# A change to a kernel

A Trainium2 kernel in Tile. Each change is traced through the code before it is run; then its result is given, and at the end why.

## The inputs

From the reference program:

~~~python
D_MODEL = 1024
BATCH = 1
SEQ = 512
DEPTH = 2
N_MIXERS = 4
RMS_EPS = 1e-6
LN_EPS = 1e-5
NEG_INF = -1e30
BIG = 1e9
D_FF = -(-8 * D_MODEL // (3 * 256)) * 256
CONV_WIDTH = 31
NSA_HEAD_DIM = 64
NSA_HEADS = D_MODEL // NSA_HEAD_DIM
NSA_KV_GROUPS = 4
NSA_CMP_BLOCK = 32
NSA_CMP_STRIDE = 16
NSA_SLC_BLOCK = 64
NSA_TOP_N = 16
NSA_LOCAL_BLOCKS = 2
NSA_WINDOW = 512
NSA_Q_CHUNK = 32
NSA_PROJ = NSA_HEADS * NSA_HEAD_DIM + 6 * NSA_KV_GROUPS * NSA_HEAD_DIM + 3 * NSA_HEADS
ROPE_THETA = 500000.0
ROPE_DIMS = NSA_HEAD_DIM // 4
S5_GROUP = 16
S5_STATE = 64
S5_N_GROUPS = D_MODEL // S5_GROUP
POOL_WINDOWS = (2, 4, 8, 16)
POOL_GROUP = D_MODEL // len(POOL_WINDOWS)
kernel_name = 'hybrid_conv_nsa_s5_pool_trunk'
~~~

The reference program's inputs, by name, type and shape:

~~~text
x: float32 [1, 512, 1024]
positions: int32 [512]
norm_mix: float32 [2, 1024]
norm_ffn: float32 [2, 1024]
ffn_w_in: float32 [2, 1024, 5632]
ffn_w_out: float32 [2, 2816, 1024]
conv_w_in: float32 [1, 1024, 2048]
conv_b_in: float32 [1, 2048]
conv_w_dw: float32 [1, 31, 1024]
conv_b_dw: float32 [1, 1024]
conv_ln_g: float32 [1, 1024]
conv_ln_b: float32 [1, 1024]
conv_w_out: float32 [1, 1024, 1024]
nsa_w_in: float32 [1, 1024, 2608]
nsa_q_gain: float32 [1, 64]
nsa_k_gain: float32 [1, 3, 64]
nsa_cmp_pos: float32 [1, 2, 32, 64]
nsa_cmp_w1: float32 [1, 2, 2048, 64]
nsa_cmp_b1: float32 [1, 2, 64]
nsa_cmp_w2: float32 [1, 2, 64, 64]
nsa_w_out: float32 [1, 1024, 1024]
s5_lam_re: float32 [0, 64, 64]
s5_lam_im: float32 [0, 64, 64]
s5_log_step: float32 [0, 64]
s5_b_re: float32 [0, 64, 64, 16]
s5_b_im: float32 [0, 64, 64, 16]
s5_c_re: float32 [0, 64, 16, 64]
s5_c_im: float32 [0, 64, 16, 64]
s5_d: float32 [0, 1024]
s5_w_glu: float32 [0, 1024, 2048]
s5_b_glu: float32 [0, 2048]
pool_w: float32 [0, 4, 256, 256]
pool_scale: float32 [0, 1024]
~~~

## The kernel

This version passes the check below. Parts that the changes do not touch are left out, as marked.

~~~python
import math
from contextlib import ExitStack
import numpy as np
import concourse.bass as bass
import concourse.tile as tile
from concourse import mybir
from concourse._compat import with_exitstack
F32 = mybir.dt.float32
F32R = mybir.dt.float32r
BF16 = mybir.dt.bfloat16
I32 = mybir.dt.int32
AF = mybir.ActivationFunctionType
ALU = mybir.AluOpType
AX = mybir.AxisListType
PSUM = bass.MemoryType.PSUM
P = 128
T = 512
D = 1024
NK = 8
FF = 2816
NF = 22
DH = 64
TAPS = 31
NCMP = 31
NEG = -1e30
RMS_EPS = 1e-6
LN_EPS = 1e-5
SCALE = DH ** -0.5
V_NM0, V_NF0, V_NM1, V_NF1 = 0, 8, 16, 24
V_BA, V_BG, V_BDW, V_LNG, V_LNB = 32, 40, 48, 56, 64
V_QG, V_KG, V_CB = 72, 73, 76
V_INVF, V_SGN = 78, 79
NVEC = 80
C_ID = 0
C_CADD = 128
C_CMUL = C_CADD + 256
NCST = C_CMUL + 128
N_MASK = 0
N_VM = 128
N_SEL = N_VM + 256
N_ST = N_SEL + 64
N_E = N_ST + 12
NNSA = N_E + 768
DVE_CONV = (0, 2, 3)
POOL_CONV = (1,)
PE_CONV = (4, 5, 6, 7)
SHARED = {2: 9, 3: 13}
SHIFTED = (3,)
TAPS_AT = {2: (4, 3), 3: (4, 3), 4: (4, 3), 5: (4, 3), 6: (4, 3), 7: (4, 3)}
LN_ORDER = (0, 1, 2, 3)
BAND_BUFS = 3
SPLIT = {7: 2}
EH = 2
CONV_AT = {4: ("s", "d3"), 6: ("n0",), 7: ("n1", "c4"),
           8: ("w", "c5", "c6", "p", "m0", "m1", "g0", "g1", "n2", "n3", "c7", "m2", "m3", "t", "g2", "g3")}
NLN = len(LN_ORDER)
PH_B = 48
NPH = PH_B + 8 * len(PE_CONV)
WARM0 = 10
WARMS = {"t": 2, "r": 5}
SUM_V = (0, 3)
QV_ORDER = (0, 1, 2, 3, 4, 5, 6, 7, 8, 9)
VW = (304, 256)
NSA_HOOKS = ("", "", "a", "b", "", "", "", "lc")
Q_MID = {0: ("oa", "kz"), 1: ("ob",), 2: ("k0", "k1", "cm", "kr"), 4: ("s2", "qz", "m", "v3"), 5: ("qr",),
         6: ("s3", "v4"), 7: ("n1", "s4", "v5")}
Q_END = {0: ("ka",), 1: ("kc",), 2: ("k2", "k3", "v2"), 3: ("k4", "k5"), 4: ("qa",), 5: ("qc", "o"), 6: ("n0",),
         7: ("p", "p0")}
VHOOKS = (((("s5", "p1"), "z1", (), ("zr", "z2")), ("p4", (), (), ()),
           ("z3", "p5", ("n2", "p6"), ("n3", "p2", "p3", "p7"))),
          (((), (), "S0", "S1"), ("S2", "S3", ("S4", "p8"), "S5"), ((), "S6", "S7", ())))
EVAC_V = ((1, 3), (1, 3))
STK_P = (0,)
ATT = {
    "PE": "f11:2 f01:2 a S00 S01 S03 b C:2 S02 c S12 f00:1 O2:2 O0:2 O1:2 O3:2 S13 S11 S10 f2:1 d f10:1",
    "DVE": "a R13:1 r02:1 R11:1 R10:1 b Ef10:2 L:3 R00 R01 r12:1 Ef01:2 R03 R02 r10:1 c R12 d r00",
    "ACT": "X02:1 Ef00:2 H:3 a Ef2:2 X13:1 X12:1 Ef11:2 b X00 X10:1 X11:1 X01 c X03 d",
    "POOL": "W02:1 a b W12:1 c W10:1 d W00",
}
W_AT = (14, 16)
# ... lines 81 to 92 stand in the diff
UC = NO * P
QU = QCOLS // UC
OUT_SEQ = (1, 4, 2, 3, 5, 6, 7)
OUT_RAW = {1: 0, 4: 1, 7: 3}
OUT_SUMS = ((2, 3, (2,)), (3, 3, (2, 0)), (5, 3, (2, 0, 1)), (6, 0, (2,)))
OUT_NEW = tuple(z[0] for z in OUT_SUMS)
PLAIN = [[(m, f) for m, a, b in z for f in range(a, b)] for z in (
    ((0, 0, 4), (1, 0, 4)), ((2, 0, 4), (0, 4, 6), (1, 4, 6)), ((2, 4, 6), (3, 0, 6)), ((4, 0, 6), (5, 0, 2)),
    ((5, 2, 6), (6, 0, 4)), ((6, 4, 6), (7, 0, 6)))]
PLAIN_AT = {(4, 1): 3, (3, 0): 4, (5, 1): 5}
PAIRS = [range(i, min(i + 2, NO)) for i in range(0, NO, 2)]
def _two_pi_pieces():
    rest, out = 2.0 * math.pi, []
    for _ in range(4):
        e = math.floor(math.log2(rest))
        q = 2.0 ** (e - 4)
        piece = math.floor(rest / q) * q
        out.append(piece)
        rest -= piece
    out.append(float(np.float32(rest)))
    return out
@with_exitstack
def trunk(ctx: ExitStack, tc: tile.TileContext, A, out):
    nc = tc.nc
    cst = ctx.enter_context(tc.tile_pool(name="cst", bufs=1))
    xp = ctx.enter_context(tc.tile_pool(name="xp", bufs=1))
    wp = ctx.enter_context(tc.tile_pool(name="wp", bufs=3))
    tp = ctx.enter_context(tc.tile_pool(name="tp", bufs=2))
    hx = [ExitStack()]
    hps = [hx[0].enter_context(tc.tile_pool(name="hp", bufs=1, reuse_waits="tile"))]
    cnt = [0]
    def nm(s):
        cnt[0] += 1
        return f"{s}_{cnt[0]}"
    units = []
    def add(name, i, cols):
        units.append((A[name][i], cols))
    for i in range(4):
        add("cw_s", i, 512)
    for i in range(14):
        add("cw_in", i, 1024)
    for i in range(4):
        add("cw_os", i, 1024)
    for i in range(4):
        add("cw_o", i, 1024)
    def quarter(l, q, u):
        return A["fw_q"][l * 4 + q][:, UC * u:UC * u + UC], UC
    def add_ffn(l):
        for i in range(4):
            add("fw_s", l * 4 + i, 1024)
        n = 2 * (NREG - 2) + NST
        for i in range(n):
            add("fw_in", l * n + i, 1024)
        for i in range(3):
            add("fw_p", l * len(PLAIN) + i, 1024)
        for z in OUT_SEQ:
            for u in range(QU):
                if z in OUT_RAW:
                    units.append(quarter(l, OUT_RAW[z], u))
                if (z, u) in PLAIN_AT:
                    add("fw_p", l * len(PLAIN) + PLAIN_AT[z, u], 1024)
    add_ffn(0)
    for i in range(4):
        add("nw_s", i, 1024)
    for i in range(4):
        add("nw_k", i, 1024)
    for z in QV_ORDER:
        if z < 8:
            add("nw_q", z, 1024)
        else:
            w = VW[z - 8]
            add(f"nw_v{z - 8}a", 0, 3 * w)
            add(f"nw_v{z - 8}a", 1, 3 * w)
            add(f"nw_v{z - 8}b", 0, 2 * w)
    for i in range(8):
        add("nw_o", i, 1024)
    add_ffn(1)
    raws, raw_dma, split, los = {}, {}, {}, set()
    pin = {}
    def after(a, b):
# ... lines 173 to 186 left out
        t = wp.tile([P, 1024], F32, tag="wr", name=f"wr{i}")
# ... lines 188 to 222 left out
    x = [xp.tile([P, T], F32, tag=f"x{m}", name=f"x{m}") for m in range(NK)]
    for m in range(NK):
# ... lines 225 to 230 left out
    wdw = cb.tile([P, NK * TAPS], F32, name="wdw")
# ... lines 232 to 245 left out
        held(nc.tensor.matmul(ps, wh, xh, start=first, stop=False))
        held(nc.tensor.matmul(ps, wh, xl, start=False, stop=False))
        held(nc.tensor.matmul(ps, wl, xh, start=False, stop=last))
# ... lines 249 to 268 left out
    hh, hl = [None] * NK, [None] * NK
# ... lines 270 to 276 left out
        sq = acc if m == 0 else tp.tile([P, T], F32, tag="sq", name=nm("sq"))
# ... lines 278 to 287 left out
        return tp.tile([P, T], F32, tag="acc", name=nm("acc"), bufs=1)
# ... lines 289 to 305 left out
    def proj_start(pool, tag, xh, xl, hooks=None, pre=None, low_last=False):
# ... lines 307 to 310 left out
        for i in range(4):
            wh, wl = next_w()
            for k2 in range(2):
                k = 2 * i + k2
                if pre and k + 1 < NK:
                    pre(k + 1)
                for m in range(4):
                    c = slice(k2 * T + m * P, k2 * T + (m + 1) * P)
                    if low_last:
                        first, last = k == 0, k == NK - 1
# ... lines 321 to 329 left out
                    mm3(pss[m], wh[:, c], wl[:, c], xh[k], xl[k], k == 0, k == NK - 1)
# ... lines 331 to 337 left out
    def proj_tile(pool, tag, xh=None, xl=None, mid=None, fixed=False):
# ... lines 339 to 341 left out
        for k in range(NK):
            c = slice(k * P, (k + 1) * P)
            if fixed:
# ... lines 345 to 347 left out
                kept(nc.tensor.matmul(ps, wl[:, c], xh[k], start=False, stop=k == NK - 1))
            else:
                mm3(ps, wh[:, c], wl[:, c], xh[k], xl[k], k == 0, k == NK - 1)
# ... lines 351 to 375 left out
    def conv_module():
        acc = new_acc()
        with ExitStack() as cx:
# ... lines 379 to 385 left out
            u = [cp.tile([P, 32 + T], F32, tag=f"u{i}", name=f"u{i}") for i in range(NK)]
            for i in range(NK):
                nc.gpsimd.memset(u[i][:, :32], 0.0)
            vch = [t[:, 32:] for t in u]
            vt = [None] * NK
# ... lines 391 to 397 left out
            for k in range(NK):
# ... lines 399 to 403 left out
                for m in range(2):
                    c = slice(k % 2 * 256 + m * P, k % 2 * 256 + (m + 1) * P)
                    mm3(pend[m], wh[:, c], wl[:, c], hh[k], hl[k], k == 0, k == NK - 1)
                sum_x(k, acc, nc.vector, k in SUM_V)
            held = ct.tile([P, 1], F32, name="held", bufs=1)
            tc.keep_in_program_order(nc.gpsimd.tensor_copy(held, hl[NK - 1][:, :1]))
# ... lines 410 to 614 left out
            def at(i):
                for z in CONV_AT.get(i, ()):
                    if z == "s":
                        ln_shift(LN_ORDER[0])
                    elif z == "p":
                        some_taps(len(taps))
                    elif z[0] == "d":
                        conv_on_v(int(z[1:]))
                    elif z == "t":
                        ln_tok()
                    elif z == "w":
                        sh["w"] = pc.tile([P, T], F32, tag="pc", name="warm")
                    elif z[0] == "n":
                        sh[z] = ln_stat(LN_ORDER[int(z[1:])])
                    elif z[0] == "m":
                        ln_sum(int(z[1:]), sh["n" + z[1:]])
                    elif z[0] == "g":
# ... lines 632 to 635 left out
            for i in range(1, NK):
# ... lines 637 to 651 left out
            glu(NK - 1, *pend)
            after_glu(NK - 1)
# ... lines 654 to 660 left out
            w_hi(18)
            w_lo(18)
            rs, mr = ln_rows()
            px.close()
            po = cx.enter_context(tc.tile_pool(name="po", bufs=6, space=PSUM, reuse_waits="tile"))
            ah, al = [], []
            chain = {sh["end"].ins.engine: sh["end"]}
            def kept(z):
                chain[z.ins.engine] = after(z, chain.get(z.ins.engine))
                return z
            def ln_low(i):
                h_, l_, y = box[i]
                kept(nc.vector.tensor_tensor(l_, y, h_, ALU.subtract))
            def ln_out(i):
                if i in PE_CONV:
                    vch[i] = cp.tile([P, T], F32, tag="c", bufs=4, name=f"c{i}")
                    kept(nc.vector.tensor_tensor(by_phase(vch[i]), vt[i], by_phase(mr), ALU.subtract))
                else:
                    kept(nc.vector.tensor_tensor(vch[i], vch[i], mr, ALU.subtract))
                pin[ALU] = kept(nc.vector.tensor_tensor(vch[i], vch[i], rs, ALU.mult))
                y = ct.tile([P, T], F32, tag="A", bufs=3, name=f"lny{i}")
                if i == 0:
                    box["a"] = [cp.tile([P, NK, T], F32R, tag="bd", bufs=BAND_BUFS, name=f"a{s}") for s in range(2)]
                h_, l_ = (z[:, i, :] for z in box["a"])
                for z in (h_, y):
                    pin[AF] = kept(nc.scalar.activation(z, vch[i], AF.Silu, scale=v(V_LNG + i), bias=v(V_LNB + i)))
                box[i] = h_, l_, y
                ah.append(h_)
                al.append(l_)
                if i:
                    ln_low(i - 1)
                if i == NK - 1:
                    ln_low(i)
            box = {}
            pss = proj_start(po, "po", ah, al, pre=ln_out, low_last=True)
            state["behind"] = None
            pin.clear()
            acc = new_acc()
            follow = dict(chain) | {last["pool"].ins.engine: last["pool"]}
            def table(dt):
                return cp.tile([P, 8, 68], dt, tag="uf", bufs=len(PE_CONV), name=nm("tab")).rearrange(
                    "p a b -> p (a b)")[:, :T]
            tables = list(rope_tables(table, lambda z: after(z, follow[z.ins.engine])))
            for m in range(NK):
                ps = pss[m] if m < 4 else proj_tile(po, "po", ah, al)
                nc.vector.tensor_tensor(x[m], x[m], ps, ALU.add)
                finish_x(m, V_NF0, acc, nc.vector)
                for _ in range(3 if m > 2 else 0):
                    if tables:
                        tables.pop(0)()
            assert not tables
        return acc
    def ffn(acc, gnext, layer):
        gcol = (V_NF0, V_NF1)[layer]
        H = T // 2
        pe = tc.keep_in_program_order
        with ExitStack() as cx:
            fp = cx.enter_context(tc.tile_pool(name="fp", bufs=1, side="right", reuse_waits="tile"))
            ft = cx.enter_context(tc.tile_pool(name="ft", bufs=1, side="right", reuse_waits="tile"))
            pm = cx.enter_context(tc.tile_pool(name="fpm", bufs=6, space=PSUM, reuse_waits="tile"))
            pa = cx.enter_context(tc.tile_pool(name="fpa", bufs=2, space=PSUM, reuse_waits="tile"))
            so = cx.enter_context(tc.tile_pool(name="so", bufs=1, side="right", reuse_waits="tile"))
            sx = ExitStack()
            sb = sx.enter_context(tc.tile_pool(name="sb", bufs=1, side="right", reuse_waits="tile"))
            sw = sx.enter_context(tc.tile_pool(name="sw", bufs=1, side="right", reuse_waits="tile"))
            box = {}
            def norm_1():
                with tc.high_priority(offset=200):
                    box["r"] = norm_a(acc, pa, "pa")
            def norm_2():
                box["R"] = norm_b(box["r"], pa, "pa")
            hold[0] = "pe"
            pss = proj_start(pm, "pm", hh, hl, {FFN_H[0]: norm_1, FFN_H[1]: norm_2})
            hold[0] = False
            R = box["R"]
            ah, al, ys = {}, {}, {}
            def divide(f, pool):
                ah[f] = pool.tile([P, T], F32R, tag=f"ah{f}", name=nm("ah"))
                al[f] = pool.tile([P, T], F32R, tag=f"al{f}", name=nm("al"))
                held(nc.scalar.activation(ah[f], ys[f], AF.Copy))
                held(nc.vector.tensor_tensor(al[f], ys[f], ah[f], ALU.subtract))
            def new_y(f):
                k = f - NREG
                if f < EARLY or f == NREG - 1 or k >= 2 * NK:
                    ys[f] = tp.tile([P, T], F32, tag="sq", name=nm("y"))
                elif k < 0 and f < NREG - 1:
                    ys[f] = fp.tile([P, T], F32, tag=f"y{f}", name=nm("y"))
                else:
                    ys[f] = hps[0].tile([P, T], F32, tag=f"h{'hl'[k // NK]}{k % NK}", name=nm("y"))
                return ys[f]
            def act(f, pG, pU):
                g = ft.tile([P, T], F32, tag="g", name=nm("g"))
                nc.vector.tensor_tensor(g, pG, R, ALU.mult)
                nc.scalar.activation(g, g, AF.Silu)
                y = new_y(f)
                nc.vector.tensor_tensor(y, pU, R, ALU.mult)
                nc.vector.tensor_tensor(y, y, g, ALU.mult)
                if f < EARLY:
                    with tc.high_priority(offset=-60):
                        divide(f, fp)
            bo = []
            def operand(c):
                z, zt = (sw.tile([P, 2 * T], F32, tag="gagb"[c % 2 * 2:][:2] + e, name=nm("z")) for e in "hl")
                for i in range(2):
                    nc.vector.scalar_tensor_tensor(z[:, i * T:(i + 1) * T], x[c + 4 * i], v(gcol + c + 4 * i), R,
                                                   ALU.mult, ALU.mult)
                b11, b12, b21, b22 = (z[:, i * H:(i + 1) * H] for i in range(4))
                nc.vector.tensor_tensor(zt[:, :T].rearrange("p (a b) -> p a b", a=2),
                                        z[:, :T].rearrange("p (a b) -> p a b", a=2),
                                        z.rearrange("p (a b) -> p a b", a=2)[:, :, H:], ALU.subtract)
                nc.vector.tensor_tensor(zt[:, T:T + H], zt[:, :H], b22, ALU.add)
                nc.vector.tensor_tensor(zt[:, T + H:], b21, zt[:, T:T + H], ALU.subtract)
                o_ = sb.tile([P, NB, 2, H], F32R, tag=f"bo{c}", name=nm("bo"))
                h_, l_ = o_[:, :, 0, :], o_[:, :, 1, :]
                nc.scalar.activation(h_[:, 0], b11, AF.Copy, scale=-1.0)
                nc.vector.scalar_tensor_tensor(l_[:, 0], b11, -1.0, h_[:, 0], ALU.mult, ALU.subtract)
                for d, e in ((slice(1, 3), z[:, T:]), (slice(3, NB), zt)):
                    e = e.rearrange("p (a b) -> p a b", b=H)
                    nc.scalar.activation(h_[:, d], e, AF.Copy)
                    nc.vector.tensor_tensor(l_[:, d], e, h_[:, d], ALU.subtract)
                bo.append(o_)
            S, S2, raw, part = {}, {}, {}, {}
            def fw_x(n):
                return A["fw_x"][layer * NST + n]
            def s_load(n):
                if n < NST:
                    raw[n] = sw.tile([P, T], F32, tag="r22", bufs=2, name=nm("r22"))
                    nc.sync.dma_start(raw[n], fw_x(n)[:, :T])
            sums = {}
            def s_base(k, u, eng=None):
                p, q_, _ = OUT_SUMS[k]
                n = "S6" if p == 6 else "S"
                if k == 0 and u < 3:
                    sums[n, u] = so.tile([P, 2 * T], F32, tag="S", bufs=3, name=nm("So"))[:, :UC]
                else:
                    sums[n, u] = fo.tile([P, UC], F32, tag=f"{n}{u}", name=nm("So"))
                pe((eng or nc.sync).dma_start(sums[n, u], quarter(layer, q_, u)[0]))
            def s_more(k, u):
                p, _, qs = OUT_SUMS[k]
                pe(nc.gpsimd.dma_start(sums["S6" if p == 6 else "S", u], quarter(layer, qs[-1], u)[0], accum_op=ALU.add))
            def s_pre(n):
                if n < NST:
                    S[n] = so.tile([P, 2 * T], F32, tag="S", bufs=3, name=nm("S"))
                    pe(nc.gpsimd.dma_start(S[n], fw_x(n)[:, :2 * T]))
                else:
                    s_base(0, n - NST, nc.gpsimd)
            def s_acc(n):
                if n < NST:
                    pe(nc.gpsimd.dma_start(S[n].rearrange("p (a b) -> p a b", a=2),
                                           fw_x(n)[:, None, 2 * T:].to_broadcast([P, 2, T]), accum_op=ALU.add))
                else:
                    s_more(0, n - NST)
            def s_add(n):
                if n < NST:
                    w = raws[u0 + n]
                    t = S2[n] = sw.tile([P, 2 * T], F32, tag="S2", name=nm("S2"))
                    pe(nc.vector.tensor_tensor(t[:, :T], S[n][:, :T], w[:, :T], ALU.add))
                    pe(nc.vector.tensor_tensor(t[:, T:], t[:, :T], w[:, T:2 * T], ALU.add))
            def s_part(n, key, *of):
                h_ = sw.tile([P, len(of) * T], F32R, tag=key + "h", name=nm("sh"))
                l_ = sw.tile([P, len(of) * T], F32R, tag=key + "l", name=nm("sl"))
                for i, z in enumerate(of):
                    c = slice(i * T, (i + 1) * T)
                    pe(nc.scalar.activation(h_[:, c], z, AF.Copy))
                    pe(nc.vector.tensor_tensor(l_[:, c], z, h_[:, c], ALU.subtract))
                part[n, key] = (h_, l_)
            def s_g1(n):
                if n < NST:
                    s_part(n, "ga", S[n][:, :T], S2[n][:, :T])
# ... lines 830 to 851 left out
            def tail(q):
                product(q["a"], part[q["n"], "gc"], 0, 6, False, True)
                def post():
                    y, g = new_y(NREG + q["n"]), q["g"]
# ... lines 856 to 905 left out
            u0 = state["next"] + 2 * (NREG - 2)
# ... lines 907 to 909 left out
            for f in range(2, NREG):
                mids = []
                for z in range(2):
                    mids.append(proj_tile(pm, "pm"))
                    i = 2 * (f - 2) + z
                    if i in OPERAND_AT:
                        with tc.high_priority(offset=-120):
                            operand(OPERAND_AT[i])
                    if i < 2:
                        s_acc(i)
                    if i == 2 * (NREG - 2) - 2:
                        s_add(0)
                    if i == 2 * (NREG - 2) - 1:
# ... lines 923 to 934 left out
            def plain(w, blocks, k0=0):
                wh, wl = w
                for k, (m, f) in enumerate(blocks, k0):
# ... lines 938 to 940 left out
                    mm3(pss[m], wh[:, c], wl[:, c], ah[f], al[f], f == 0, f == EARLY + LATE - 1)
# ... lines 942 to 953 left out
            def half(h, i, t):
                return ys[EARLY + LATE + NO * h + i][:, t * H:(t + 1) * H]
# ... lines 956 to 1007 left out
            def out_add(p, j):
# ... lines 1009 to 1013 left out
                if gnext is None:
                    if p == 5:
                        pe(nc.sync.dma_start(out[m], x[m]))
                    elif p in (6, 7):
                        pe(nc.sync.dma_start(out[m][:, t * H:(t + 1) * H], xs))
                elif p in (5, 7):
# ... lines 1020 to 1039 left out
            for f in range(EARLY, EARLY + LATE):
# ... lines 1041 to 1061 left out
            for n, (p, u) in enumerate(slots):
# ... lines 1063 to 1066 left out
                elif state["next"] < state["end"]:
# ... lines 1068 to 1075 left out
                if p == "P":
                    plain(w, PLAIN[u])
                    behind.extend(lambda m=m: keep_plain(m) for m, f in PLAIN[u] if f == EARLY + LATE - 1)
# ... lines 1079 to 1105 left out
    def nsa(acc, gnext):
# ... lines 1107 to 1512 left out
        def v_mm(hf, wn, pst, k0, n, w, hooks):
            wh, wl = wn
            both = w > 256
            for t in range(4):
                for k in range(k0, k0 + n):
# ... lines 1518 to 1520 left out
                    sp = k == NK - 1 and (both or t % 2 == 1)
# ... lines 1522 to 1527 left out
                ends = hf == 0 and k0 + n == NK
# ... lines 1529 to 1578 left out
        def run(*zs):
            for z in zs:
                if isinstance(z, tuple):
                    run(*z)
                elif z in extra:
# ... lines 1584 to 1721 left out
        def core(work):
# ... lines 1723 to 1729 left out
            for w in range(1, last_w + 1):
                for e, q in ATT.items():
                    for z in q.split():
# ... lines 1733 to 1736 left out
                        elif 0 <= n < N and (n or z[0] not in "SRXrW") and (z != "C" or n % 2 == 0) and (z not in "HL" or n % 2):
# ... lines 1738 to 1769 left out
            def do(e, z, n, fn):
# ... lines 1771 to 1774 left out
                elif z[0] == "S":
                    score_mm(U_(n, int(z[1])), int(z[2]))
                    rings["S"].append([("R" + z[1:], n)])
                elif z[0] in "RXrW":
                    {"R": score_max, "X": score_exp, "r": inverse, "W": weigh}[z[0]](U[n, int(z[1])], int(z[2]))
                elif z[0] == "f":
                    flip(both(n), z)
                    rings["p2"].append([("E" + z, n)])
                elif z[0] == "E":
                    flipped(both(n), z[1:], e)
                    rings[FLIPS[z[1:]][0]].append([(f"O{kc}", n) for _, kc in FLIPS[z[1:]][1:]])
                elif z[0] == "O":
# ... lines 1787 to 1828 left out
        with ExitStack() as sx:
            po = pool(sx, "apo", 8, space=PSUM, **rw)
            acc = new_acc()
            for m in range(NK):
# ... lines 1833 to 1875 left out
def _layout(a):
    f = {k: np.asarray(a[k]) for k in a}
    o = {}
    o["xT"] = f["x"][0].T.reshape(NK, P, T)
# ... lines 1880 to 1901 left out
    bdw = f["conv_b_dw"][0].reshape(NK, 16, 8)
# ... lines 1903 to 1905 left out
    o["wdw"] = wdw.reshape(TAPS, NK, P).transpose(2, 1, 0).reshape(P, NK * TAPS)
# ... lines 1907 to 1919 left out
    def tiles(w):
        n = w.shape[1] // P
        return w.reshape(NK, P, n, P).transpose(2, 1, 0, 3).reshape(n, P, 1024)
# ... lines 1923 to 1932 left out
    for l in range(2):
# ... lines 1934 to 1936 left out
        r = 2 * (NREG - 2)
# ... lines 1938 to 1940 left out
        w = f["ffn_w_out"][l].reshape(NF, P, NK, P)
        fp.extend(np.concatenate([w[f, :, m] for m, f in z], 1)[None] for z in PLAIN)
        for m in range(2):
            for h in range(2):
                z = w[EARLY + LATE + NO * h:EARLY + LATE + NO * (h + 1), :, 4 * m:4 * m + 4]
# ... lines 1946 to 1953 left out
    for hf in range(2):
        z = kv[1 + hf][1] if hf else np.concatenate([kv[1][1], gt], 1)
        z = z.reshape(NK, P, VW[hf]).transpose(1, 0, 2)
# ... lines 1957 to 1967 left out
def kernel(**inputs):
# ... lines 1969 to 1974 left out
    out = nc.dram_tensor("outT", (NK, P, T), F32, kind="ExternalOutput").ap()
# ... lines 1976 to 1980 left out
~~~

## The check

Each version is built for the chip and then run in the instruction-level simulator with its race detector on. The run must end, and the outputs must be finite and agree with the reference within bounds. A version can fail by a data race, a semaphore race, a deadlock, NaN or inf, wrong values, a read of memory that it has not written, or a refusal by the build. The simulator fills memory that was never written with NaN and refuses most reads of bytes that still belong to an earlier tile. Tile gives a tile its slot at its first write; tiles of one tag take their slots in the order in which the code first writes them, while other ready work may be reordered; a deadlock over slots is found when the kernel is built. The race detector takes semaphore waits and drains, with what follows from them, as order. Queue order serves between TensorE's matmuls and transposes, except in the row-tile case below; on another engine it does not order a compute instruction's write after an earlier compute instruction's read, whatever the distance. It also counts as data races, when nothing orders them, two engines on one PSUM bank and 32-partition quadrant, reads included; two matmuls from different row tiles of one tiling mode into one bank and quadrant; and two Pool instructions in which different Q7 cores both read or both write the same 16 partitions, the cores being counted from each operand's start partition. A wait on an engine's compute instruction covers its earlier compute instructions. Most reads of SBUF or PSUM bytes last written under another tensor's name are refused, padding included.

## Change 1, to the kernel above

~~~diff
--- before.py
+++ after.py
@@ -81,12 +81,12 @@
 SQB = 4
 Q2B = 3
 FFN_H = ((1, 1), (3, 0))
-NREG = 5
+NREG = 4
 NST = NF - NREG
 NB = 7
 WIDE = (1, 2, 4, 6)
 EARLY = 4
-OPERAND_AT = {0: 0, 2: 1, 3: 2, 4: 3}
+OPERAND_AT = {0: 0, 1: 1, 2: 2, 3: 3}
 LATE = 2
 NO = (NF - EARLY - LATE) // 2
 QCOLS = 4 * NO * P
~~~

### Trace

1. The diff has one hunk.
 - `NREG` goes 5 to 4, so `NST = NF - NREG` goes 17 to 18. It touches the loop `range(2, NREG)`, the unit list, `fw_x` indices, `u0`, the slots named by `new_y`, and `r` in `_layout`.
 - `OPERAND_AT` goes from trips 0, 2, 3, 4 to 0, 1, 2, 3. It touches `bo0..3` and the `ga`/`gb` slots of pool `sw`.

2. Do trips and operands match? `range(2, 4)` gives f = 2, 3 and `i = 2 * (f - 2) + z` = 0, 1, 2, 3. All four keys are met, so `bo` gets four entries in order c = 0..3. The old key 4 would never have been met; the new table has none. `operand` reads `R`, set by `R = box["R"]` before this loop.

3. Does the weight stream agree? `add_ffn` adds `n = 2 * (NREG - 2) + NST` = 4 + 18 = 22 `fw_in` units against 6 + 17 = 23. The regular part takes one unit per `proj_tile`, four in all. Since `u0 = state["next"] + 2 * (NREG - 2)`, the index `raws[u0 + n]` names the first of the 18 remaining. `_layout` forms `r = 2 * (NREG - 2)` = 4 from the same name. Its following lines are left out. `NO` = (22-4-2)/2 = 8, `QCOLS` = 4096, and `PLAIN` do not use `NREG`.

4. Is `s_add(0)` met with its data? It runs at i = 2, formerly i = 4; `s_acc(0)` ran at i = 0 and `s_acc(1)` at i = 1. In both versions `next` is u0 - 1 after that trip's tile, so the distance to `raws[u0]` is unchanged. At i = 3, `operand(3)` is issued after `s_add(0)` rather than before it. It writes `gbh`/`gbl` and `bo3`, whereas `s_add` writes `S2`, so they share no slot. `operand(3)` precedes the i = 3 hook in the code; that hook's body is left out.

5. Do `ga`/`gb` slots cycle? c = 0 and 2 take `gah`/`gal`, c = 1 and 3 take `gbh`/`gbl`, each one buffer of [P, 1024]. Operand 2's write waits on operand 0's reads, which end with the subtract into `bo0`. Those need only x, its gain column and R, so nothing waits backwards.

6. Where do the y tiles go? `k = f - NREG` equals the Strassen step n.
 - f = 0..3: `f < EARLY`, tag `sq`.
 - f = 4 (k = 0): `hh0`; formerly f = 4 was `NREG - 1` in `sq`.
 - f = 12 (k = 8): `hl0`.
 - f = 19 (k = 15): `hl7`.
 - f = 20, 21 (k = 16, 17): `k >= 2 * NK`, tag `sq`.

 The y branch for `k < 0` is not reached in either version. The last reads of `hh`/`hl` as operands are by the regular tiles, and those do not depend on the steps' y tiles, so `hh0` can be freed.

7. Can `sq` starve? `tp` has `bufs=2`. ys[2] and ys[3] release after `divide`, which writes `ah`/`al` in `fp`. Then ys[20] and ys[21] hold both slots, where formerly ys[21] held one. `half(h, i, t)` reads ys[6 + 8h + i]; h = 1, i = 6, 7 are these two. In layer 0 a next user is `finish_x`, whose m > 0 branch takes `tp.tile([P, T], F32, tag="sq")`, apparently reached at `elif p in (5, 7)`. Does any operand of product 6 or 7 read ys[20] only after that write, in a fixed order? The operand lines, 956 to 1007, are left out.

8. What the printed lines say on it: reading a y does not need `finish_x`'s result, since y comes from step products and R. A cycle thus needs a kept order on one engine that puts the `sq` write before the operand read. None is printed. `finish_x` must also deliver hi/lo tiles for the next module, while ys[14], ys[15] and others occupy the `h` tags; that suggests y reads are over early, though the pool there is not shown. The question stays open but unsupported.

9. Sizes: no tag grows. `S`, `r22` and `S2` keep shape; `fw_x` holds 18 blocks per layer in DRAM. `s_pre(n)` switches at `n < NST`, so `s_base(0, n - NST)` still starts at u = 0. PSUM pools are untouched.

10. Values: regular tiles cover f = 0..3, steps cover f = 4 + n, n = 0..17, so all 22 are made once. LATE f = 4, 5 come from n = 0, 1, long before their division.

11. Weighing: the riskiest access is ys[20] beside ys[21] in the two `sq` slots; `k >= 2 * NK` places them legally. A slot deadlock at layer 0's `finish_x` is possible but rests on unseen order. The forecast is a pass, with deadlock the main alternative.

Verdict before the run: it passes the check (chance of passing: 63 in 100).

### Result

The version deadlocked.

~~~text
DeadlockException: Deadlock detected!
Tile wr69_5578 (needed by I-5579, InstDMACopy from kernel.py::188) is waiting for a slot of tag 'wr' of pool 'wp' (bufs=3); all of that tag's slots are held by wr66_4919, wr67_5124, wr68_5339.
Tile sq_603_5380 (needed by I-5381, InstActivation from kernel.py::281) is waiting for a slot of tag 'sq' of pool 'tp' (bufs=2); all of that tag's slots are held by y_512_4419, y_520_4507.
If the tiles on a line above must be live at the same time, raise bufs= for their tag or give some of them another tag.
  line 1976, in kernel: with tile.TileContext(nc, schedule_with_timeline_sim=True) as tc:
~~~

## Trying a fix

`sq_603_5380`, the square that `finish_x` likely takes at left-out line 281, finds both `sq` slots held by `y_512_4419` and `y_520_4507`. `wr69_5578` is the fourth raw unit of product 7, queued behind `wr66` to `wr68`. With `NREG` = 4, `k = f - NREG` gives 16 and 17 for f = 20 and 21, so both take `sq` and last into the products; before, `sq` held f = 4, likely freed by the late `divide`, and f = 21. Steps 7 and 8 left this open. Eighteen y tiles, f = 4 to 21, need places: 16 `h` tags and two in `sq`. This repair gives `sq` a short-lived one and frees one slot. Counting from `EARLY + 1` restores the old map in existing space; a third buffer or the `fp` branch would add 2 KiB.

~~~diff
--- before.py
+++ after.py
@@ -741,6 +741,6 @@
                 held(nc.vector.tensor_tensor(al[f], ys[f], ah[f], ALU.subtract))
             def new_y(f):
-                k = f - NREG
-                if f < EARLY or f == NREG - 1 or k >= 2 * NK:
+                k = f - EARLY - 1
+                if k < 0 or k >= 2 * NK:
                     ys[f] = tp.tile([P, T], F32, tag="sq", name=nm("y"))
                 elif k < 0 and f < NREG - 1:
~~~

Now f = 0 to 4 and 21 take `sq`, and f = 5 to 20 take `hh0` to `hl7`, exactly the placement of the passing kernel. The product phase and `finish_x` therefore meet the same slots, and no space is added. The new element is that f = 4 is written by step 0, after `divide` of f = 2 frees its slot. Left-out hooks that assume `NREG` = 5 or a kept order around the shorter regular loop are the remaining risk. Chance of passing: 85 in 100.

The patched version passed the check.

The run confirms that the recount from `EARLY + 1` removes the deadlock in the build and that the outputs stay correct; the patched version was not run on a chip. The patch cures the fault for the check, adds no order and keeps all of the change. Which left-out line frees f = 4 remains a guess. The `elif k < 0 and f < NREG - 1` branch of `new_y` stays unreachable and could go.

## Why change 1 failed

The deciding rule is the check's: a tile takes its slot at its first write, so a scratch write waits while long-lived tiles hold every slot of its tag. Before the change `NREG` equalled `EARLY + 1`, so counting the `h` tags from `NREG` started them at f = 5 and let one tile alone stay in `sq` to the end. The exact edge that closes the cycle is in left-out lines.

On a chip. The build stops while the instructions are being ordered, so no program exists and nothing reaches a chip.

The trace in hindsight. Step 7 found the place: it counted ys[20] and ys[21] in both `sq` slots and named `finish_x` as a next user. Step 8 then leaned on the guess that "y reads are over early". Its claim that a cycle needs a kept order on one engine is too narrow: waits for slots, with the fixed order of first writes within a tag such as `wr`, can be part of a cycle too, and many lines are left out. The message names both tags, `wr` and `sq`.

Printed lines pointed the other way. `OUT_SEQ = (1, 4, 2, 3, 5, 6, 7)` puts products 6 and 7 last, while `elif p in (5, 7)` points to work on finished columns already at product 5. So an `sq` tile is likely wanted while later products still need ys[20] and ys[21], though which product reads which half is not printed.

Step 6 listed the new places without asking what the old ones had secured. There f = 4 sat in `sq`, and it is divided with the `LATE` tiles, which likely happens before the products need scratch. Step 11 named the right access as riskiest, but called it legal from the tag choice alone.

To carry over. When a changed constant moves one more long-lived tile into a tag shared with short-lived scratch, count the tiles live at once against `bufs`, and find the next write of that tag that must come before their last read.
